# Gated convolution block, multi-head latent attention, output projection and final RMSNorm

A Trainium2 kernel in raw Bass, and a series of changes to it. Each change is traced through the code, then its result is given.

The kernel runs five hand-written engine streams that are ordered only by counted semaphores. The fp32 operands of the weight and attention products are each split into a high float32r part, which ACT copies, and a low part, which DVE or Pool gets by subtraction, and PE sums the products in PSUM. `ps` has four pairs of 2 KiB banks; in the prologue, transposed units of `x` pass through pairs 2 and 3 while the first two weight tiles accumulate in pairs 0 and 1. Weights pass through two slots, and offsets such as `lo_done`, `tile_done` and `slot_free` turn a tile number into a semaphore count. Attention then runs over four head pairs of eight steps each, with scores, exponentials, transposed probabilities and value products spread over PE, ACT, DVE and Pool.

## The inputs

The reference program's inputs, by name, type and shape:

~~~text
x: float32 [1, 1024, 1024]
positions: int32 [1, 1024]
a_norm: float32 [1, 1024]
a_w_in: float32 [1, 1024, 4096]
a_conv: float32 [1, 3, 1024]
a_w_out: float32 [1, 1024, 1024]
kv_norm: float32 [1024]
w_dkv: float32 [1024, 288]
ckv_norm: float32 [256]
w_ukv: float32 [256, 1024]
b_norm: float32 [1, 1024]
b_w_in: float32 [1, 1024, 896]
b_q_norm: float32 [1, 384]
b_w_uq: float32 [1, 384, 768]
b_w_out: float32 [1, 512, 1024]
final_norm: float32 [1024]
~~~

## The kernel

This version passes the check below. Parts that the changes do not touch are left out, as marked.

~~~python
from contextlib import ExitStack
import numpy as np
import concourse.bass as bass
from concourse import mybir
F32 = mybir.dt.float32
F32R = mybir.dt.float32r
BF16 = mybir.dt.bfloat16
I32 = mybir.dt.int32
ALU = mybir.AluOpType
ACT = mybir.ActivationFunctionType
AX_X = mybir.AxisListType.X
P = 128
S = 1024
D = 1024
KC = D // P
TB = S // P
HALF = 512
CONV_WIDTH = 3
HEADS = 8
PAIRS = HEADS // 2
NOPE, ROPE, VH = 64, 32, 64
RH = ROPE // 2
KV_RANK, Q_RANK = 256, 384
CKV, CQ = KV_RANK // P, Q_RANK // P
GC = HEADS * VH // P
SCALE = 1.0 / float(np.sqrt(np.float64(NOPE + ROPE)))
EPS = 1e-6
THETA = 10000.0
MASK = -3.0e38
ROUND = 1.5 * 2.0 ** 23
TWO_PI_A = 6.28125
TWO_PI_B = float(np.float32(2 * np.pi - TWO_PI_A))
TWO_PI_C = float(2 * np.pi - TWO_PI_A - np.float64(np.float32(2 * np.pi - TWO_PI_A)))
PI_IN = 3.1415925
C_ID, C_SEL, C_ONE, C_FREQ, C_TURN, C_PHASE, C_POW, C_MASK = 0, 128, 256, 257, 258, 259, 260, 261
C_END = C_MASK + 4 * P
G_OFF = [0, KC, 2 * KC, 3 * KC, 3 * KC + CKV, 3 * KC + CKV + CQ]
G_ROWS = G_OFF[-1] + CONV_WIDTH * KC
# ... lines 39 to 58 left out
def trunk(nc, x, positions, a_norm, a_w_in, a_conv, a_w_out, kv_norm, w_dkv, ckv_norm, w_ukv,
# ... lines 60 to 69 left out
    x2_d = nc.dram_tensor("x2_scratch", [S, D], F32, kind="Internal").ap()
    x2_d = x2_d.rearrange("(t p) d -> p t d", p=P)
    with ExitStack() as ctx:
        def sem(name):
            return ctx.enter_context(nc.semaphore(name))
        base = (nc.sbuf_base + 31) // 32 * 32
        small = [base]
        def const_sb(name, shape, dt=F32):
            n = int(np.prod(shape[1:])) * (2 if dt == BF16 else 4)
            t = nc.alloc_sbuf_tensor_at(name, shape, dt, offset=small[0])
            small[0] += (n + 31) // 32 * 32
            return t
# ... lines 82 to 95 left out
        K = 1024
        def at(name, kib, shape, dt=F32):
            return nc.alloc_sbuf_tensor_at(name, shape, dt, offset=arena + kib * K)
# ... lines 99 to 120 left out
        zc = at("zc", 112, [P, CKV + CQ, S])
        tq = [at("tq0", 132, [P, S]), at("tq1", 136, [P, S])]
        pos_i = at("pos_i", 140, [P, S], I32)
        pos_f = at("pos_f", 144, [P, S])
        turns = at("turns", 148, [P, S])
        angle = at("angle", 152, [P, S])
        acc_q = at("acc_q", 209, [P, S])
        rk_wide = at("rk_wide", 205, [P, TB, P])
        rq_wide = at("rq_wide", 209, [P, TB, P])
        zk = at("zk", 213, [2 * ROPE, S])
        ckv_h = at("ckv_h", 140, [P, CKV, S], F32R)
        ckv_l = at("ckv_l", 148, [P, CKV, S], F32R)
        cq_h = at("cq_h", 188, [P, CQ, S], F32R)
        cq_l = [at(f"cq_l{k}", o, [P, S], F32R) for k, o in enumerate((156, 205, 209))]
        x2_st = [at("x2_st0", 156, [P, D]), at("x2_st1", 188, [P, D])]
        q_h = [at("qe_h", 0, [P, S], F32R), at("qo_h", 8, [P, S], F32R)]
        q_l = [at("qe_l", 4, [P, S], F32R), at("qo_l", 12, [P, S], F32R)]
        k_h = [at("ke_h", 16, [P, S], F32R), at("ko_h", 24, [P, S], F32R)]
        k_l = [at("ke_l", 20, [P, S], F32R), at("ko_l", 28, [P, S], F32R)]
# ... lines 140 to 167 left out
        ps = ctx.enter_context(nc.psum_tensor("ps", [P, 4, 2 * HALF], F32))
# ... lines 169 to 252 left out
        N_A, N_O = 4 * KC, KC
# ... lines 254 to 256 left out
        N_B = len(b_tiles)
        E_ROPE, E_Q, E_G = CKV, CKV + 1, CKV + 1 + CQ
        LAST = B0 + N_B - 1
        Z_TILES = [0, 1, E_Q, E_Q + 1, E_Q + 2]
        def fills(n):
            rope = B0 + E_ROPE
            return 16 * (n // 2 + 1) + (32 if n >= rope and n % 2 == rope % 2 else 0)
        def lo_done(n):
            return n + 3
        def tile_done(n):
            return n + 3
        def slot_free(n):
            return n + 1
        def evacuated(n):
            return n + 5
        CONSTS = 6
        block = ctx.enter_context(nc.Block())
        @block.sync
        def _(sp):
            def load_w_in(j, t, part):
                sp.dma_start(raw[:, t % 2], w_in_d[:, :, bass.ds(j * P + (part * D - P), P)]
                             ).then_inc(s_raw[t % 2], 16)
            def rows(n, source):
                return g_rows[G_OFF[n]:G_OFF[n] + source.shape[0], :], source
# ... lines 281 to 322 left out
            def write_x2(t):
                sp.wait_ge(s_x2s, t + 1)
                sp.dma_start(x2_d[:, t, :], x2_st[t % 2][:]).then_inc(s_x2w[t % 2], 16)
            load_b(0)
            load_b(1)
            sp.wait_ge(s_tile, tile_done(B0 - 1))
            sp.dma_start(pos_i[:], positions[0:1, :].broadcast_to([P, S])).then_inc(s_pos, 16)
            for e in range(2, N_B):
# ... lines 331 to 362 left out
            for w in s_x2w:
                sp.wait_ge(w, 16 * TB // 2)
            sp.wait_ge(s_t, 20 * PAIRS)
            def write_out(t):
                sp.wait_ge(s_y, t + 1)
                sp.dma_start(out_d[:, t, :], y_out[t % 2][:]).then_inc(s_out[t % 2], 16)
# ... lines 369 to 382 left out
        STEPS = [(h, g) for h in range(2) for g in (3, 0, 2, 1)]
        UNITS = {1: (["k0"], ["k1"]), 2: (["v0"], ["qe0"]), 3: ([], ["qe1"]), 4: (["v1"], ["qo0"]),
                 5: ([], ["vt0"]), 6: (["qo1"], ["vt1"]), 7: ([], ["r0", "r1"])}
        PROJ = [u for s in range(1, 7) for part in UNITS[s] for u in part]
        ORDER = PROJ + ["r0", "r1"]
        BY_ACT = ("k0", "k1", "v0", "v1", "vt0", "vt1")
        BY_DVE = ("qe0", "qe1", "qo0", "qo1", "r0", "r1")
        PRO_BANKS = (2, 3, 4, 5)
        def units_of(step, last):
            return UNITS.get(step, ([], [])) if not last or step == 7 else ([], [])
        def pj_count(c, name):
            if c is None:
                return PROJ.index(name) + 1
            return 12 * c + (10 + ORDER.index(name) + 1)
        def pj_count_last(name):
            return 10 + 12 * (PAIRS - 1) + ("r0", "r1").index(name) + 1
        def act_count(c, name):
            return BY_ACT.index(name) + 1 if c is None else 6 * c + (6 + BY_ACT.index(name) + 1)
        SPLITS = ("ke", "qe", "ve", "ko", "vo", "qo")
        def dve_count(c, name, last=False):
            if c is None:
                return BY_DVE.index(name) + 1
            if last:
                return 4 + 6 * (PAIRS - 1) + ("r0", "r1").index(name) + 1
            return 6 * c + (4 + BY_DVE.index(name) + 1)
        def next_scores(step, last):
            if step < 7:
                return STEPS[step + 1] + (2 * (step + 1),)
            return None if last else STEPS[0] + (16,)
        def t_before(step):
            return sum(g + 1 for _, g in STEPS[:step])
        def split_done(c, what):
            return 6 * c + (SPLITS.index(what) + 1)
        @block.tensor
        def _(pe):
            def products(dst, wh, wl, xh, xl, nk, before=None, halves=(0, 1), mid=None):
                for half in halves:
                    if half == 1 and mid is not None:
# ... lines 421 to 429 left out
                return mm
            def tile(slot, pair, xh, xl, before=None, **more):
                return products(ps[:, pair], lambda k: w_h[:, slot, k, :], lambda k: w_l[:, slot, k, :],
                                lambda k, c: xh[:, k, c], lambda k, c: xl[:, k, c], KC, before,
                                **more)
            def widened(dst, wide):
                for t in range(TB):
                    mm = nc.tensor.transpose(dst[:, t * P:(t + 1) * P], wide[:, t, :], ident)
                return mm
            def square_sums(dst, of, first):
                for t in range(TB):
                    mm = nc.tensor.matmul(dst[:, first + t:first + t + 1], of[:, t * P:(t + 1) * P],
                                          ones, start=True, stop=True)
                return mm
# ... lines 444 to 448 left out
            pe.wait_ge(s_gt, 1)
            def x_units(first, last):
                for u in range(first, last):
                    half, k = u // KC, u % KC
                    bank = ps[:, 2 + u % 4 // 2, u % 2 * HALF:(u % 2 + 1) * HALF]
                    if u >= 4:
                        pe.wait_ge(s_xlo, u - 3)
                    for t in range(4):
                        if k == 0:
                            pe.wait_ge(s_x[4 * half + t], 16)
                        mm = nc.tensor.transpose(bank[:, t * P:(t + 1) * P],
                                                 x_in[:, 4 * half + t, k * P:(k + 1) * P], ident)
                    mm.then_inc(s_xtp, 1)
            def first_tiles(n, half):
                if half == 0:
                    pe.wait_ge(s_wlo, lo_done(n))
                return tile(n % 2, n, act_h, act_l, halves=(half,),
                            before=lambda k: pe.wait_ge(s_xlo, half * KC + k + 1))
            x_units(0, KC)
            first_tiles(0, 0)
            x_units(KC, KC + KC // 2)
            first_tiles(1, 0)
            x_units(KC + KC // 2, 2 * KC)
            first_tiles(0, 1).then_inc(s_tile, 1)
            first_tiles(1, 1).then_inc(s_tile, 1)
            pe.wait_ge(s_xlo, 2 * KC)
            pe.wait_ge(s_const, 16 * CONSTS)
            nc.tensor.transpose(ps[:, 2, 0:G_ROWS], g_rows[:], ident[0:G_ROWS, 0:G_ROWS]
                                ).then_inc(s_gtp, 1)
            pe.wait_ge(s_rw, 1)
            widened(ps[:, 3], r_wide).then_inc(s_rt, 1)
            pe.wait_ge(s_gt, 2)
            def a_tile(j, t):
                pe.wait_ge(s_wlo, lo_done(4 * j + t))
                pe.wait_ge(s_ev, slot_free(4 * j + t))
                tile(t % 2, t, act_h, act_l).then_inc(s_tile, 1)
            a_tile(0, 2)
            a_tile(0, 3)
            with pe.Fori(1, KC) as j:
                for t in range(4):
                    a_tile(j, t)
            def y_ready(k):
                if k in (0, KC - 1):
                    pe.wait_ge(s_ylo, KC - 1 if k == 0 else KC)
            with pe.Fori(0, KC // 2) as i:
                for t in range(2):
                    pe.wait_ge(s_wlo, lo_done(OUT0 + 2 * i + t))
                    pe.wait_ge(s_ev, evacuated(OUT0 + 2 * i + t - 2))
                    tile(t, t, y_h, y_l, y_ready).then_inc(s_tile, 1)
            def x2_ready(k):
                if k in (0, KC - 1):
                    pe.wait_ge(s_x2lo, KC - 1 if k == 0 else KC)
            def b_tile(e, mid=None):
                n = B0 + e
                pe.wait_ge(s_wlo, lo_done(n))
                if e != 2:
                    pe.wait_ge(s_ev, evacuated(n - (2 if e < 2 else 3)))
                tile(n % 2, e % 3, act_h, act_l, x2_ready if e == 0 else None, mid=mid
                     ).then_inc(s_tile, 1)
            def stream_back(t):
                if t >= 1:
                    pe.wait_ge(s_x2s, t)
                for k in range(KC):
                    mm = nc.tensor.transpose(ps[:, 3, k * P:(k + 1) * P],
                                             xt[:, k, t * P:(t + 1) * P], ident)
                mm.then_inc(s_x2t, 1)
            def q_rms():
                pe.wait_ge(s_cn, CKV)
                widened(ps[:, 3], rq_wide).then_inc(s_rt, 1)
            def rotated_key():
                pe.wait_ge(s_kr, 1)
                pe.wait_ge(s_cn, CKV + CQ)
                for half in range(2):
                    mm = nc.tensor.matmul(ps[:, 3, half * HALF:(half + 1) * HALF],
                                          cst[0:2 * ROPE, C_SEL:C_SEL + P],
                                          zk[:, half * HALF:(half + 1) * HALF], start=True, stop=True)
                mm.then_inc(s_krp, 1)
# ... lines 526 to 607 left out
            def attention(c, last):
# ... lines 609 to 631 left out
                def times_v(step):
                    h, g = STEPS[step]
                    pe.wait_ge(s_o, 8 * c + (step + 1))
                    pe.wait_ge(s_splo, split_done(c, "vo" if h else "ve"))
                    for kb in range(2 * g + 2):
                        if kb % 2 == 0:
                            pe.wait_ge(s_tl, 20 * c + (2 + t_before(step) + kb // 2 + 1))
                        for part in (pt_h[step % 2], pt_l[step % 2]):
                            mm = nc.tensor.matmul(ps[:, 3, 0:2 * P], vv[h][:, kb, :], part[:, kb, :],
# ... lines 641 to 643 left out
                def unit(name):
                    if name == "r0":
                        pe.wait_ge(s_rsw, c + 1)
                    if name == "k0" or (last and name == "r0"):
                        pe.wait_ge(s_pjv, 6 * c + 4)
                    else:
                        was = ORDER[ORDER.index(name) - 1]
                        if was in BY_ACT:
                            pe.wait_ge(s_pja, act_count(c, was))
                        else:
                            pe.wait_ge(s_pjv, dve_count(c, was, last))
                    if name == "k0":
                        pe.wait_ge(s_ulo, c + 2)
                    if name == "vt0":
                        pe.wait_ge(s_pja, act_count(c, "v1"))
                    project(name, c, 7)
                for step, (_, g) in enumerate(STEPS):
# ... lines 661 to 680 left out
            def last_products(t, half, chunks):
                rows = slice(t * P, (t + 1) * P)
                cols = slice(half * HALF, (half + 1) * HALF)
                for k in chunks:
                    for i, (a, b) in enumerate(((og_h, wb_h), (og_h, wb_l), (og_l, wb_h))):
                        mm = nc.tensor.matmul(ps[:, t % 2, cols], a[:, k, rows], b[:, k, cols],
                                              start=(k == 0 and i == 0),
                                              stop=(k == GC - 1 and i == 2))
                return mm
# ... lines 690 to 701 left out
        def _(act):
            def copy(dst, src, **more):
                return nc.scalar.activation(dst, src, ACT.Copy, **more)
            def weight_hi(n, slot):
                act.wait_ge(s_tile, slot_free(n))
                copy(w_h[:, slot], raw[:, slot]).then_inc(s_whi, 1)
            act.wait_ge(s_gtp, 1)
            copy(gt[:, 0:KC], ps[:, 2, 0:KC]).then_inc(s_gt, 1)
            def x_hi(u):
                half, k = u // KC, u % KC
                bank = ps[:, 2 + u % 4 // 2, u % 2 * HALF:(u % 2 + 1) * HALF]
                act.wait_ge(s_xtp, u + 1)
                copy(act_h[:, k, half * HALF:(half + 1) * HALF], bank).then_inc(s_xhi, 1)
            act.wait_ge(s_wg, 1)
            weight_hi(0, 0)
            for u in range(KC + KC // 2):
                x_hi(u)
            act.wait_ge(s_wg, 2)
            weight_hi(1, 1)
            for u in range(KC + KC // 2, 2 * KC):
                x_hi(u)
            for t in range(TB):
                nc.scalar.activation(junk[:, t, :], x_in[:, t, :], ACT.Square,
                                     accum_out=ssq[:, t:t + 1]).then_inc(s_xsq, 1)
            act.wait_ge(s_gtp, 2)
            copy(gt[:, KC:], ps[:, 2, KC:G_ROWS]).then_inc(s_gt, 1)
            act.wait_ge(s_rt, 1)
            copy(r_bc[:], ps[:, 3]).then_inc(s_rsb, 1)
            def gained_hi(n, slot):
                act.wait_ge(s_wg, n + 1)
                weight_hi(n, slot)
            def b_weight_hi(e):
                act.wait_ge(s_wg, N_A + 2 + e + 1)
                weight_hi(B0 + e, (B0 + e) % 2)
# ... lines 736 to 744 left out
            def stream(i, t, last):
# ... lines 746 to 752 left out
                act.wait_ge(s_ev, evacuated(2 * i + n0))
                copy(act_h[:, m, :], xt[:, m, :]).then_inc(s_x2hi, 1)
                nc.scalar.activation(sq[t][:], xt[:, m, :], ACT.Square).then_inc(s_x2sq, 1)
            with act.Fori(0, KC // 2 - 1) as i:
# ... lines 757 to 760 left out
            def staged(t):
                act.wait_ge(s_x2t, t + 1)
                if t >= 2:
                    act.wait_ge(s_x2w[t % 2], 16 * (t // 2))
                copy(x2_st[t % 2][:], ps[:, 3]).then_inc(s_x2s, 1)
            def gate_silu(z):
                act.wait_ge(s_ev, evacuated(B0 + E_G + z))
                nc.scalar.activation(gate[:, z, :], gate[:, z, :], ACT.Silu).then_inc(s_gsilu, 1)
# ... lines 769 to 803 left out
            gate_silu(2)
            act.wait_ge(s_tile, tile_done(LAST))
            act.wait_ge(s_krp, 1)
            copy(k_h[0][NOPE:P, :], ps[NOPE:P, 3]).then_inc(s_krhi, 1)
            copy(k_h[1][0:NOPE, :], ps[0:NOPE, 3]).then_inc(s_krhi, 1)
            def proj_evac(name, c):
                if name not in BY_ACT:
                    return
                half = int(name[-1])
                bank = PRO_BANKS[PROJ.index(name) % 4] if c is None else 7
                src = ps[:, bank // 2, bank % 2 * HALF:(bank % 2 + 1) * HALF]
                act.wait_ge(s_pj, pj_count(c, name))
                if c is not None and name == "k0":
                    act.wait_ge(s_splo, split_done(c, "ko"))
                if c is not None and name == "vt0":
                    act.wait_ge(s_splo, split_done(c, "vo"))
                if name[:2] == "vt":
                    dst = v_f[:, 4 * half:4 * half + 4, :].rearrange("p a b -> p (a b)")
                else:
                    dst = (k_f if name[0] == "k" else v_t)[:, half * HALF:(half + 1) * HALF]
                copy(dst, src).then_inc(s_pja, 1)
            def split_hi(what):
                odd = 1 if what[1] == "o" else 0
                rows = slice(NOPE, P) if odd else slice(0, NOPE)
                if what[0] == "q":
                    op = copy(q_h[odd][:], q_f[odd][:])
                elif what[0] == "k":
                    op = copy(k_h[odd][rows, :], k_f[rows, :])
                else:
                    op = copy(vv[odd][:, :, 0:VH], v_f[:, :, odd * VH:(odd + 1) * VH])
                op.then_inc(s_sphi, 1)
            for name in PROJ:
                proj_evac(name, None)
                if name == "k1":
                    act.wait_ge(s_pja, act_count(None, "k1"))
                    split_hi("ke")
                if name == "qe1":
                    act.wait_ge(s_pjv, dve_count(None, "qe1"))
                    split_hi("qe")
            gate_silu(3)
            def exps(number, c, step, q):
                h, g = STEPS[step % 8]
                width = (g + 1) * 2 * P
                act.wait_ge(s_mx, 16 * c + (number + 1))
                slot = 2 * (step % 2) + q
                nc.scalar.activation(prob[q][:, 0:width], ps[:, q, 0:width], ACT.Exp,
                                     bias=smaxn[:, slot:slot + 1], scale=SCALE,
                                     accum_out=rsum[:, h, 2 * g + q:2 * g + q + 1]).then_inc(s_exp, 1)
            exps(0, 0, 0, 0)
            exps(1, 0, 0, 1)
            act.wait_ge(s_pja, act_count(None, "vt1"))
            split_hi("ve")
            def attention(c, last):
                def o_low(step):
                    act.wait_ge(s_pv, 8 * c + (step + 1))
                    copy(o_lo[:], ps[VH:P, 3, 0:2 * P]).then_inc(s_om, 1)
                def og_hi(k):
                    act.wait_ge(s_og, k + 1)
                    copy(og_h[:, k, :], og[:, k, :]).then_inc(s_ogh, 1)
                for step, (h, g) in enumerate(STEPS):
                    before, after = units_of(step, last)
                    def hi(i):
                        n = t_before(step) + i
                        act.wait_ge(s_t, 20 * c + (n + 1))
                        copy(pt_h[step % 2][:, 2 * i:2 * i + 2, :].rearrange("p a b -> p (a b)"),
                             ps[:, 2, n % 2 * HALF:(n % 2 + 1) * HALF]).then_inc(s_th, 1)
                    for i in range(min(2, g + 1)):
                        hi(i)
                    for name in before:
                        proj_evac(name, c)
                    for i in range(2, g + 1):
                        hi(i)
                    if step == 0:
                        act.wait_ge(s_pja, 6 * c + 6)
                        split_hi("ko")
                        split_hi("vo")
                        if not last:
                            act.wait_ge(s_u, 192 * c + 384)
                            act.wait_ge(s_pj, 12 * c + 10)
                            copy(u_h[:], u_raw[:]).then_inc(s_uhi, 1)
                    if step == 1:
                        act.wait_ge(s_pjv, 6 * c + 4)
                        split_hi("qo")
                    if step == 3 and not last:
                        act.wait_ge(s_s, 16 * c + 8)
                        act.wait_ge(s_pja, act_count(c, "k1"))
                        split_hi("ke")
                    if step == 4 and not last:
                        act.wait_ge(s_pjv, dve_count(c, "qe1"))
                        split_hi("qe")
                    if step == 7 and not last:
                        act.wait_ge(s_pja, act_count(c, "vt1"))
                        split_hi("ve")
                    if last and 1 <= step <= GC:
                        k = step - 1
                        act.wait_ge(s_wb[k % 2], 16 * (k // 2 + 1))
                        copy(wb_h[:, k, :], wb_raw[k % 2][:]).then_inc(s_wbh, 1)
                    nxt = next_scores(step, last)
                    if nxt is not None:
                        nh, ng, number = nxt
                        act.wait_ge(s_t, 20 * c + (t_before(step) + g + 1))
                        if number == 16:
                            act.wait_ge(s_rr, c + 1)
                        exps(number, c, step + 1, 0)
                        exps(number + 1, c, step + 1, 1)
                    if last and step == 7:
                        act.wait_ge(s_s, 16 * PAIRS)
                        og_hi(0)
                    if step >= 1:
                        o_low(step - 1)
                    for name in after:
                        proj_evac(name, c)
                    if last and step == 7:
                        og_hi(1)
                    if step == 7:
                        o_low(step)
                    if last and step == 7:
                        og_hi(2)
# ... lines 922 to 925 left out
            for t in range(TB):
                for half in range(2):
# ... lines 928 to 932 left out
                    nc.scalar.activation(x3_sq[:, cols], x3[t % 2][:, cols], ACT.Square,
                                         accum_out=ssq[:, n:n + 1]).then_inc(s_x3q, 1)
        @block.gpsimd
        def _(pool):
            def rsqrt(first, n, waited):
                pool.wait_ge(s_ms, waited)
                nc.gpsimd.tensor_tensor(rms[:, first:first + n], msq[:, first:first + n],
                                        cst[:, C_POW:C_POW + 1].broadcast_to([P, n]),
                                        ALU.pow).then_inc(s_pow, 1)
            def weight_gain(n, fill, slot, gain):
                pool.wait_ge(s_raw[slot], fill)
                nc.gpsimd.tensor_tensor(raw[:, slot], raw[:, slot],
                                        gain.unsqueeze(2).broadcast_to([P, KC, P]), ALU.mult
                                        ).then_inc(s_wg, 1)
            pool.wait_ge(s_gt, 1)
            weight_gain(0, 16, 0, g_a)
            weight_gain(1, 16, 1, g_a)
            pool.wait_ge(s_const, 16 * CONSTS)
            rsqrt(0, TB, 1)
            with pool.Fori(0, KC - 1) as j:
# ... lines 953 to 955 left out
            weight_gain(N_A - 1, fills(N_A - 1), 1, g_a)
            pool.wait_ge(s_wg, N_A)
            for n in (OUT0, OUT0 + 1):
                pool.wait_ge(s_raw[n % 2], fills(n))
                pool.sem_inc(s_wg, 1)
            pool.wait_ge(s_gt, 2)
            for e in range(N_B):
                n = B0 + e
# ... lines 964 to 966 left out
            rsqrt(0, 2 * TB, 4)
            def split_lo(what, number):
                odd = 1 if what[1] == "o" else 0
                rows = slice(NOPE, P) if odd else slice(0, NOPE)
                pool.wait_ge(s_sphi, number + 1)
                if not isinstance(number, int) or number > 0:
                    pool.wait_ge(s_splo, number)
                if what[0] == "q":
                    dst, src, hi = q_l[odd][:], q_f[odd][:], q_h[odd][:]
                elif what[0] == "k":
                    dst, src, hi = k_l[odd][rows, :], k_f[rows, :], k_h[odd][rows, :]
                else:
                    dst, src = vv[odd][:, :, VH:2 * VH], v_f[:, :, odd * VH:(odd + 1) * VH]
                    hi = vv[odd][:, :, 0:VH]
                nc.gpsimd.tensor_tensor(dst, src, hi.bitcast(F32), ALU.subtract).then_inc(s_splo, 1)
            for number, what in enumerate(("ke", "qe", "ve")):
                split_lo(what, number)
            def widen(c, done):
                pool.wait_ge(s_rr, c + 1)
                pool.wait_ge(s_splo, done)
                wide = [P, TB, 2, VH]
                nc.gpsimd.tensor_tensor(
                    rs_wide[:], rrec[:].rearrange("p h t -> p t h").unsqueeze(3).broadcast_to(wide),
                    ones.unsqueeze(2).unsqueeze(3).broadcast_to(wide), ALU.mult).then_inc(s_rsw, 1)
            with pool.Fori(0, PAIRS - 1) as c:
                for number, what in enumerate(("ko", "vo", "qo", "ke", "qe")):
                    split_lo(what, 6 * c + (3 + number))
                widen(c, 6 * c + 8)
                pool.wait_ge(s_rsw, c + 1)
                split_lo("ve", 6 * c + 8)
            for number, what in enumerate(("ko", "vo", "qo")):
                split_lo(what, 6 * (PAIRS - 1) + 3 + number)
            for k in range(GC):
                pool.wait_ge(s_wbh, k + 1)
                nc.gpsimd.tensor_tensor(wb_l[:, k, :], wb_raw[k % 2][:], wb_h[:, k, :].bitcast(F32),
                                        ALU.subtract).then_inc(s_wbl, 1)
            widen(PAIRS - 1, 6 * PAIRS)
            for t in range(TB):
                pool.wait_ge(s_fms, t + 1)
                nc.gpsimd.tensor_tensor(rms[:, t:t + 1], msq[:, 1:2], cst[:, C_POW:C_POW + 1],
                                        ALU.pow).then_inc(s_fr, 1)
        @block.vector
        def _(dve):
            tt, ts, stt = nc.vector.tensor_tensor, nc.vector.tensor_scalar, nc.vector.scalar_tensor_tensor
            def weight_lo(n, slot):
                dve.wait_ge(s_whi, n + 1)
                tt(w_l[:, slot], raw[:, slot], w_h[:, slot].bitcast(F32), ALU.subtract
                   ).then_inc(s_wlo, 1)
            def mean_square(src, first, n, width):
                ts(msq[:, first:first + n], src, 1.0 / width, EPS, ALU.mult, ALU.add).then_inc(s_ms, 1)
            def widen(wide, first, waited):
                dve.wait_ge(s_pow, waited)
                nc.vector.tensor_copy(wide[:], rms[:, first:first + TB].unsqueeze(2)
                                      .broadcast_to([P, TB, P])).then_inc(s_rw, 1)
            dve.sem_inc(s_wlo, 2)
            dve.sem_inc(s_ev, 3)
            dve.sem_inc(s_tl, 2)
            dve.sem_inc(s_o, 1)
            nc.vector.memset(v[:, 0:CONV_WIDTH - 1], 0.0).then_inc(s_init, 1)
            def x_lo(u):
                half, k = u // KC, u % KC
                cols = slice(half * HALF, (half + 1) * HALF)
                bank = ps[:, 2 + u % 4 // 2, u % 2 * HALF:(u % 2 + 1) * HALF]
                dve.wait_ge(s_xhi, u + 1)
                tt(act_l[:, k, cols], bank, act_h[:, k, cols].bitcast(F32), ALU.subtract
                   ).then_inc(s_xlo, 1)
            weight_lo(0, 0)
            for u in range(KC + KC // 2):
                x_lo(u)
            weight_lo(1, 1)
            for u in range(KC + KC // 2, 2 * KC):
                x_lo(u)
            dve.wait_ge(s_xsq, TB)
            mean_square(ssq[:, 0:TB], 0, TB, D)
            dve.wait_ge(s_const, 16 * CONSTS)
            nc.vector.tensor_copy(identb[:], ident).then_inc(s_init, 1)
            nc.vector.tensor_copy(maskb[:].rearrange("p a b -> p (a b)"), cst[:, C_MASK:C_END]
                                  ).then_inc(s_init, 1)
            widen(r_wide, 0, 1)
            dve.wait_ge(s_rsb, 1)
            tt(r2_bc[:], r_bc[:], r_bc[:], ALU.mult).then_inc(s_ev, 1)
            with dve.Fori(0, KC) as j:
                dve.wait_ge(s_tile, tile_done(4 * j))
                dve.wait_ge(s_ev, evacuated(4 * j - 1))
                tt(cr[:], ps[:, 0], r2_bc[:], ALU.mult).then_inc(s_ev, 1)
                weight_lo(4 * j + 2, 0)
                dve.wait_ge(s_tile, tile_done(4 * j + 1))
                dve.wait_ge(s_ev, evacuated(4 * j))
                tt(v[:, 2:2 + S], ps[:, 1], cr[:], ALU.mult).then_inc(s_ev, 1)
                weight_lo(4 * j + 3, 1)
                dve.wait_ge(s_ev, evacuated(4 * j + 1))
                ts(cv[:], v[:, 0:S], conv_w[:, 0, bass.ds(j, 1)], None, ALU.mult).then_inc(s_cv, 1)
                for w in range(1, CONV_WIDTH):
                    dve.wait_ge(s_cv, 5 * j + w)
                    stt(cv[:], v[:, w:w + S], conv_w[:, w, bass.ds(j, 1)], cv[:], ALU.mult, ALU.add
                        ).then_inc(s_cv, 1)
                dve.wait_ge(s_tile, tile_done(4 * j + 2))
                tt(gr[:], ps[:, 2], r_bc[:], ALU.mult).then_inc(s_ev, 1)
                weight_lo(4 * j + 4, 0)
                dve.wait_ge(s_cv, 5 * j + 3)
                tt(cv[:], cv[:], r_bc[:], ALU.mult).then_inc(s_cv, 1)
                dve.wait_ge(s_silu, j + 1)
                dve.wait_ge(s_cv, 5 * j + 4)
                tt(cv[:], cv[:], sg[:], ALU.mult).then_inc(s_cv, 1)
                dve.wait_ge(s_tile, tile_done(4 * j + 3))
                dve.wait_ge(s_cv, 5 * j + 5)
                tt(cv[:], cv[:], ps[:, 3], ALU.mult).then_inc(s_ev, 1)
                weight_lo(4 * j + 5, 1)
                dve.wait_ge(s_yhi, j + 1)
                tt(y_l[:, j, :], cv[:], y_h[:, j, :].bitcast(F32), ALU.subtract).then_inc(s_ylo, 1)
            nc.vector.memset(acc[:], 0.0).then_inc(s_acc, 2)
            def stream(i, t):
# ... lines 1079 to 1081 left out
                dve.wait_ge(s_xr, m + 1)
                dve.wait_ge(s_tile, tile_done(2 * i + n0))
                tt(xt[:, m, :], xt[:, m, :], ps[:, t], ALU.add).then_inc(s_ev, 1)
                weight_lo(2 * i + n0 + 2, t)
# ... lines 1086 to 1100 left out
            def evacuate(e):
                pair = ps[:, e % 3]
                dve.wait_ge(s_tile, tile_done(B0 + e))
                if e == E_ROPE:
                    tt(zk[:], pair[0:2 * ROPE, :], r_bc[0:2 * ROPE, :], ALU.mult).then_inc(s_ev, 1)
                elif e < E_G:
                    tt(zc[:, Z_TILES.index(e), :], pair, r_bc[:], ALU.mult).then_inc(s_ev, 1)
                else:
                    tt(gate[:, e - E_G, :], pair, r_bc[:], ALU.mult).then_inc(s_ev, 1)
            def sum_squares(into, frm, squares_done):
                dve.wait_ge(s_csq, squares_done)
                if squares_done == 5:
                    dve.wait_ge(s_cacc, 2)
                tt(into[:], into[:], frm[:], ALU.add).then_inc(s_cacc, 1)
            def table_step(op):
                op.then_inc(s_tab, 1)
                table[0] += 1
                dve.wait_ge(s_tab, table[0])
            rows = slice(0, 2 * ROPE)
            freq = cst[rows, C_FREQ:C_FREQ + 1]
            def whole_turns():
                dve.wait_ge(s_pos, 16)
                table_step(nc.vector.tensor_copy(pos_f[rows, :], pos_i[rows, :]))
                table_step(ts(pos_f[rows, :], pos_f[rows, :], freq, None, ALU.mult))
                table_step(ts(turns[rows, :], pos_f[rows, :], 1 / (2 * np.pi),
                              cst[rows, C_TURN:C_TURN + 1], ALU.mult, ALU.add))
                table_step(ts(turns[rows, :], turns[rows, :], ROUND, ROUND, ALU.add, ALU.subtract))
            def reduced():
                for i, part in enumerate((TWO_PI_A, TWO_PI_B, TWO_PI_C)):
                    src = pos_f if i == 0 else angle
                    table_step(stt(angle[rows, :], turns[rows, :], -part, src[rows, :],
                                   ALU.mult, ALU.add))
                table_step(ts(angle[rows, :], angle[rows, :], cst[rows, C_PHASE:C_PHASE + 1], PI_IN,
                              ALU.add, ALU.min))
            def rotary_tables():
                dve.wait_ge(s_sin, 1)
                nc.vector.tensor_copy(tq[0][NOPE:P, :], tq[1][rows, :]).then_inc(s_tab, 1)
                nc.vector.memset(tq[0][0:NOPE, :], 1.0).then_inc(s_tab, 1)
                nc.vector.memset(tq[1][NOPE:P, :], 1.0).then_inc(s_tab, 1)
                dve.wait_ge(s_ev, evacuated(B0 + E_ROPE))
                tt(zk[:], zk[:], tq[1][rows, :], ALU.mult).then_inc(s_kr, 1)
            table = [0]
            evacuate(0)
# ... lines 1144 to 1191 left out
            def proj_evac(name, c, last=False):
                if name not in BY_DVE:
                    return
                half = int(name[-1])
                cols = slice(half * HALF, (half + 1) * HALF)
                bank = PRO_BANKS[PROJ.index(name) % 4] if c is None else 7
                src = ps[:, bank // 2, bank % 2 * HALF:(bank % 2 + 1) * HALF]
                dve.wait_ge(s_pj, pj_count_last(name) if last else pj_count(c, name))
                if name[0] == "r":
                    tt(gs[:, cols], src, gate[:, c, cols], ALU.mult).then_inc(s_pjv, 1)
                    return
                odd = 1 if name[1] == "o" else 0
                if c is not None and half == 0:
                    dve.wait_ge(s_splo, split_done(c, "qo" if odd else "qe"))
                tt(q_f[odd][:, cols], src, tq[odd][:, cols], ALU.mult).then_inc(s_pjv, 1)
            for name in PROJ:
                proj_evac(name, None)
            def row_max(number, c, step, q):
                slot = 2 * (step % 2) + q
                g = STEPS[step % 8][1]
                dve.wait_ge(s_s, 16 * c + (number + 1))
                nc.vector.reduce_max(smax[:, slot:slot + 1], ps[:, q, 0:(g + 1) * 2 * P], AX_X
                                     ).then_inc(s_mxr, 1)
                dve.wait_ge(s_mxr, 16 * c + (number + 1))
                ts(smaxn[:, slot:slot + 1], smax[:, slot:slot + 1], -SCALE, None, ALU.mult
                   ).then_inc(s_mx, 1)
            row_max(0, 0, 0, 0)
            row_max(1, 0, 0, 1)
            def attention(c, last):
                def o_add(step):
                    h, g = STEPS[step]
                    dve.wait_ge(s_om, 8 * c + (step + 1))
                    tt(o_t[h * VH:(h + 1) * VH, g * 2 * P:(g + 1) * 2 * P], ps[0:VH, 3, 0:2 * P],
                       o_lo[:], ALU.add).then_inc(s_o, 1)
                def og_lo(k):
                    dve.wait_ge(s_ogh, k + 1)
                    tt(og_l[:, k, :], og[:, k, :], og_h[:, k, :].bitcast(F32), ALU.subtract
                       ).then_inc(s_ogl, 1)
                for step, (h, g) in enumerate(STEPS):
                    nxt = next_scores(step, last)
                    before, after = units_of(step, last)
                    def lo(i):
                        n = t_before(step) + i
                        dve.wait_ge(s_th, 20 * c + (n + 1))
                        dst = pt_l[step % 2][:, 2 * i:2 * i + 2, :].rearrange("p a b -> p (a b)")
                        hi = pt_h[step % 2][:, 2 * i:2 * i + 2, :].rearrange("p a b -> p (a b)")
                        tt(dst, ps[:, 2, n % 2 * HALF:(n % 2 + 1) * HALF], hi.bitcast(F32),
                           ALU.subtract).then_inc(s_tl, 1)
                    if step == 7:
                        dve.wait_ge(s_exp, 16 * c + 16)
                        nc.vector.reciprocal(rrec[:], rsum[:]).then_inc(s_rr, 1)
                    for i in range(min(2, g + 1)):
                        lo(i)
                    if nxt is not None:
                        row_max(nxt[2], c, step + 1, 0)
                        row_max(nxt[2] + 1, c, step + 1, 1)
                    for name in before:
                        proj_evac(name, c, last)
                    for i in range(2, g + 1):
                        lo(i)
                    if step == 0 and not last:
                        dve.wait_ge(s_uhi, c + 2)
                        tt(u_l[:], u_raw[:], u_h[:].bitcast(F32), ALU.subtract).then_inc(s_ulo, 1)
                    if last and step == 7:
                        og_lo(0)
                    if step >= 1:
                        o_add(step - 1)
                    for name in after[:1]:
                        proj_evac(name, c, last)
                    if last and step == 7:
                        og_lo(1)
                    if step == 7:
                        o_add(step)
                    for name in after[1:]:
                        proj_evac(name, c, last)
                dve.wait_ge(s_pjv, dve_count(c, "r1", last))
                dve.wait_ge(s_o, 8 * c + 9)
                tt(og[:, c, :], o_t[:], gs[:], ALU.mult).then_inc(s_og, 1)
                if last:
                    og_lo(2)
                    og_lo(3)
            dve.wait_ge(s_gsilu, GC)
            with dve.Fori(0, PAIRS - 1) as c:
                attention(c, False)
            attention(PAIRS - 1, True)
            def normed(t, cols):
                dve.wait_ge(s_fr, t + 1)
                if t == 0:
                    dve.wait_ge(s_gf, 16)
                if t >= 2:
                    dve.wait_ge(s_out[t % 2], 16 * (t // 2))
                stt(y_out[t % 2][:, cols], x3[t % 2][:, cols], rms[:, t:t + 1], g_f[:, cols],
                    ALU.mult, ALU.mult).then_inc(s_y, 1)
            for t in range(TB):
                dve.wait_ge(s_x2r[t % 2], 16 * (t // 2 + 1))
# ... lines 1287 to 1304 left out
_INS = ["x", "positions", "a_norm", "a_w_in", "a_conv", "a_w_out", "kv_norm", "w_dkv", "ckv_norm",
        "w_ukv", "b_norm", "b_w_in", "b_q_norm", "b_w_uq", "b_w_out", "final_norm"]
def kernel(**inputs):
# ... lines 1308 to 1313 left out
    for name, a in given.items():
        arrays[f"in_{name}"] = a
        args.append(nc.dram_tensor(f"in_{name}", a.shape, mybir.dt.from_np(a.dtype),
                                   kind="ExternalInput").ap())
    args.append(nc.dram_tensor("out", (1, S, D), F32, kind="ExternalOutput").ap())
# ... lines 1319 to 1322 left out
~~~

## The check

Each version is built for the chip and then run in the instruction-level simulator with its race detector on. The run must end, and the outputs must be finite and agree with the reference within bounds. A version can fail by a data race (a PSUM bank conflict among them), a semaphore race, a deadlock, NaN or inf, wrong values, a read of memory that it has not written, or a refusal by the build. The simulator fills memory that was never written with NaN and refuses most reads of bytes that still belong to an earlier tile.

## Change 1, to the kernel above

~~~diff
--- before.py
+++ after.py
@@ -1031,17 +1031,19 @@
                 tt(act_l[:, k, cols], bank, act_h[:, k, cols].bitcast(F32), ALU.subtract
                    ).then_inc(s_xlo, 1)
             weight_lo(0, 0)
-            for u in range(KC + KC // 2):
+            for u in range(KC):
                 x_lo(u)
             weight_lo(1, 1)
-            for u in range(KC + KC // 2, 2 * KC):
+            for u in range(KC, KC + KC // 2):
                 x_lo(u)
-            dve.wait_ge(s_xsq, TB)
-            mean_square(ssq[:, 0:TB], 0, TB, D)
             dve.wait_ge(s_const, 16 * CONSTS)
             nc.vector.tensor_copy(identb[:], ident).then_inc(s_init, 1)
             nc.vector.tensor_copy(maskb[:].rearrange("p a b -> p (a b)"), cst[:, C_MASK:C_END]
                                   ).then_inc(s_init, 1)
+            dve.wait_ge(s_xsq, TB)
+            mean_square(ssq[:, 0:TB], 0, TB, D)
+            for u in range(KC + KC // 2, 2 * KC):
+                x_lo(u)
             widen(r_wide, 0, 1)
             dve.wait_ge(s_rsb, 1)
             tt(r2_bc[:], r_bc[:], r_bc[:], ALU.mult).then_inc(s_ev, 1)
~~~

On DVE, `weight_lo(1, 1)` moves ahead of `x_lo` units 8 to 11, and units 12 to 15 move behind the constant copies and `mean_square`. Two things are to be checked: whether ACT can raise `s_whi` and `s_xsq` using only the `x_lo` units issued before DVE waits for them, and whether each PSUM bank keeps its unit until `x_lo` reads it.

DVE issues `x_lo(0)` to `x_lo(7)` and then waits for `s_whi` 2. ACT's `weight_hi(1, 1)` stands behind `x_hi(11)`, so it needs `s_xtp` 12. PE's units 8 to 11 wait for `s_xlo` 5 to 8, and `first_tiles(0, 0)` in front of them waits for at most 8. The eight units already issued cover both, so `s_whi` reaches 2.

For `s_xsq` 8, ACT must first pass `x_hi(12)` to `x_hi(15)`, which need `s_xtp` 16. PE reaches units 12 to 15 with `s_wlo` 4 from `weight_lo(1, 1)` and `s_xlo` 9 to 12 from `x_lo(8)` to `x_lo(11)`. All of these stand ahead of DVE's wait, so no circle forms.

Unit u uses one of four banks, chosen by `u % 4`, and `pe.wait_ge(s_xlo, u - 3)` holds it until `x_lo(u - 4)` is counted; DVE's FIFO queue still runs units 0 to 15 in order. The delayed units 12 to 15 lie in `ps[:, 2]` and `ps[:, 3]`. The `g_rows` transpose and `widened` overwrite those pairs only behind `pe.wait_ge(s_xlo, 2 * KC)`, so every bank keeps its unit.

Verdict: it passes the check.

Result: the version passed the check.

## Change 2, on top of change 1

~~~diff
--- before.py
+++ after.py
@@ -714,15 +714,17 @@
                 copy(act_h[:, k, half * HALF:(half + 1) * HALF], bank).then_inc(s_xhi, 1)
             act.wait_ge(s_wg, 1)
             weight_hi(0, 0)
-            for u in range(KC + KC // 2):
+            for u in range(KC):
                 x_hi(u)
             act.wait_ge(s_wg, 2)
             weight_hi(1, 1)
-            for u in range(KC + KC // 2, 2 * KC):
+            for u in range(KC, KC + KC // 2):
                 x_hi(u)
             for t in range(TB):
                 nc.scalar.activation(junk[:, t, :], x_in[:, t, :], ACT.Square,
                                      accum_out=ssq[:, t:t + 1]).then_inc(s_xsq, 1)
+            for u in range(KC + KC // 2, 2 * KC):
+                x_hi(u)
             act.wait_ge(s_gtp, 2)
             copy(gt[:, KC:], ps[:, 2, KC:G_ROWS]).then_inc(s_gt, 1)
             act.wait_ge(s_rt, 1)
@@ -858,7 +860,7 @@
                     act.wait_ge(s_pv, 8 * c + (step + 1))
                     copy(o_lo[:], ps[VH:P, 3, 0:2 * P]).then_inc(s_om, 1)
                 def og_hi(k):
-                    act.wait_ge(s_og, k + 1)
+                    act.wait_ge(s_og, k + 2)
                     copy(og_h[:, k, :], og[:, k, :]).then_inc(s_ogh, 1)
                 for step, (h, g) in enumerate(STEPS):
                     before, after = units_of(step, last)
@@ -867,20 +869,31 @@
                         act.wait_ge(s_t, 20 * c + (n + 1))
                         copy(pt_h[step % 2][:, 2 * i:2 * i + 2, :].rearrange("p a b -> p (a b)"),
                              ps[:, 2, n % 2 * HALF:(n % 2 + 1) * HALF]).then_inc(s_th, 1)
+                    nxt = next_scores(step, last)
+                    def next_exp(q):
+                        number = nxt[2]
+                        if q == 0:
+                            act.wait_ge(s_t, 20 * c + (t_before(step) + g + 1))
+                            if number == 16:
+                                act.wait_ge(s_rr, c + 1)
+                        exps(number + q, c, step + 1, q)
                     for i in range(min(2, g + 1)):
                         hi(i)
                     for name in before:
                         proj_evac(name, c)
                     for i in range(2, g + 1):
+                        if i == 3:
+                            next_exp(0)
+                            next_exp(1)
                         hi(i)
                     if step == 0:
-                        act.wait_ge(s_pja, 6 * c + 6)
-                        split_hi("ko")
-                        split_hi("vo")
                         if not last:
                             act.wait_ge(s_u, 192 * c + 384)
                             act.wait_ge(s_pj, 12 * c + 10)
                             copy(u_h[:], u_raw[:]).then_inc(s_uhi, 1)
+                        act.wait_ge(s_pja, 6 * c + 6)
+                        split_hi("ko")
+                        split_hi("vo")
                     if step == 1:
                         act.wait_ge(s_pjv, 6 * c + 4)
                         split_hi("qo")
@@ -898,18 +911,15 @@
                         k = step - 1
                         act.wait_ge(s_wb[k % 2], 16 * (k // 2 + 1))
                         copy(wb_h[:, k, :], wb_raw[k % 2][:]).then_inc(s_wbh, 1)
-                    nxt = next_scores(step, last)
-                    if nxt is not None:
-                        nh, ng, number = nxt
-                        act.wait_ge(s_t, 20 * c + (t_before(step) + g + 1))
-                        if number == 16:
-                            act.wait_ge(s_rr, c + 1)
-                        exps(number, c, step + 1, 0)
-                        exps(number + 1, c, step + 1, 1)
+                    if nxt is not None and g != 3:
+                        next_exp(0)
+                        if step == 7:
+                            o_low(6)
+                        next_exp(1)
                     if last and step == 7:
                         act.wait_ge(s_s, 16 * PAIRS)
                         og_hi(0)
-                    if step >= 1:
+                    if 1 <= step < 7 or (last and step == 7):
                         o_low(step - 1)
                     for name in after:
                         proj_evac(name, c)
@@ -994,6 +1004,10 @@
                 widen(c, 6 * c + 8)
                 pool.wait_ge(s_rsw, c + 1)
                 split_lo("ve", 6 * c + 8)
+                pool.wait_ge(s_pjv, dve_count(c, "r1"))
+                pool.wait_ge(s_o, 8 * c + 9)
+                nc.gpsimd.tensor_tensor(og[:, c, :], o_t[:], gs[:], ALU.mult).then_inc(s_og, 1)
+                pool.wait_ge(s_og, c + 2)
             for number, what in enumerate(("ko", "vo", "qo")):
                 split_lo(what, 6 * (PAIRS - 1) + 3 + number)
             for k in range(GC):
@@ -1022,6 +1036,7 @@
             dve.sem_inc(s_ev, 3)
             dve.sem_inc(s_tl, 2)
             dve.sem_inc(s_o, 1)
+            dve.sem_inc(s_og, 1)
             nc.vector.memset(v[:, 0:CONV_WIDTH - 1], 0.0).then_inc(s_init, 1)
             def x_lo(u):
                 half, k = u // KC, u % KC
@@ -1222,6 +1237,8 @@
             def attention(c, last):
                 def o_add(step):
                     h, g = STEPS[step]
+                    if step == 0:
+                        dve.wait_ge(s_og, c + 1)
                     dve.wait_ge(s_om, 8 * c + (step + 1))
                     tt(o_t[h * VH:(h + 1) * VH, g * 2 * P:(g + 1) * 2 * P], ps[0:VH, 3, 0:2 * P],
                        o_lo[:], ALU.add).then_inc(s_o, 1)
@@ -1266,10 +1283,10 @@
                         o_add(step)
                     for name in after[1:]:
                         proj_evac(name, c, last)
-                dve.wait_ge(s_pjv, dve_count(c, "r1", last))
-                dve.wait_ge(s_o, 8 * c + 9)
-                tt(og[:, c, :], o_t[:], gs[:], ALU.mult).then_inc(s_og, 1)
                 if last:
+                    dve.wait_ge(s_pjv, dve_count(c, "r1", last))
+                    dve.wait_ge(s_o, 8 * c + 9)
+                    tt(og[:, c, :], o_t[:], gs[:], ALU.mult).then_inc(s_og, 1)
                     og_lo(2)
                     og_lo(3)
             dve.wait_ge(s_gsilu, GC)
~~~

ACT's prologue, splits and next-step exponentials are reordered, and the `og` product of all pairs but the last moves from DVE to Pool. Two things are to be checked: whether `o_t` and `gs` stay unchanged until Pool's product has read them, and whether the `s_t` and `s_mx` counts awaited before `hi(3)` can be reached without `hi(3)`.

Pool's product for pair c waits for `s_pjv` 6c + 10, through `r1`, and `s_o` 8c + 9, through the eighth `o_add`. It raises `s_og` to c + 2, because `dve.sem_inc(s_og, 1)` starts the count at 1. The next writer of `o_t` is `o_add(0)` of the following pair, whose `dve.wait_ge(s_og, c + 1)` asks there for that same count. `gs` is rewritten at step 7, behind that wait on DVE. Both inputs stay unchanged. Pool's wait ends, because the splits and the `widen` that pair c asks of Pool stand ahead of the product. `pool.wait_ge(s_og, c + 2)` also separates the product from the next `split_lo`; the Trainium skill (GPSIMD Engine Reference) says Pool program order alone is no barrier between Q7 cores.

Only steps 0 and 4 have g = 3. There `next_exp(0)` waits for `s_t` at 20c + `t_before(step)` + 4, exactly the count `hi(3)` itself waits for, so it never depended on `hi(3)`.

For `s_mx`, DVE issues both `row_max` after `lo(1)` and before `lo(2)`, an order the diff leaves alone. The `lo(0)` and `lo(1)` in front of them need `hi(0)` and `hi(1)`, already issued. The scores they read come from PE, which the diff leaves alone and which already gave them before `lo(2)` and `lo(3)`; `hi(3)` feeds `lo(3)`, which stands behind them. Both counts arrive.

Verdict: it passes the check.

Result: the version passed the check.

## Change 3, on top of change 2

~~~diff
--- before.py
+++ after.py
@@ -462,9 +462,12 @@
             def first_tiles(n, half):
                 if half == 0:
                     pe.wait_ge(s_wlo, lo_done(n))
-                return tile(n % 2, n, act_h, act_l, halves=(half,),
-                            before=lambda k: pe.wait_ge(s_xlo, half * KC + k + 1))
-            x_units(0, KC)
+                def chunk_ready(k):
+                    if (n, half) == (0, 0) and k < KC - 4:
+                        x_units(k + 4, k + 5)
+                    pe.wait_ge(s_xlo, half * KC + k + 1)
+                return tile(n % 2, n, act_h, act_l, halves=(half,), before=chunk_ready)
+            x_units(0, 4)
             first_tiles(0, 0)
             x_units(KC, KC + KC // 2)
             first_tiles(1, 0)
~~~

PE now issues `x_units` 4 to 7 one at a time inside the chunk callback of `first_tiles(0, 0)`, instead of before that tile. Two things are to be checked: whether the accumulation in `ps[:, 0]` is unaffected by transposes issued between its matmuls, and whether every `s_xlo` wait in `chunk_ready` and `x_units` depends only on units already issued.

`ps[:, 0]` is banks 0 and 1. Units 4 to 7 go to `ps[:, 2 + u % 4 // 2, ...]`, which is banks 4, 5, 6 and 7, one each. The Trainium skill (PSUM — Partial Sum Buffer) states that a first matmul clears written bits only in the 2 KiB bank that holds its output. A transpose placed between two chunks therefore leaves the bits and sums of `ps[:, 0]` alone, and the next chunk still adds.

Chunk k, for k from 0 to 3, issues unit k + 4. That unit waits for `s_xlo` (k + 4) - 3 = k + 1, the same count the chunk waits for next. Counts 1 to 4 come from units 0 to 3, which `x_units(0, 4)` issued.

Chunks 4 to 7 wait for 5 to 8, which come from units 4 to 7, issued in chunks 0 to 3. ACT runs `x_hi(0)` to `x_hi(7)` right after `weight_hi(0, 0)`, and DVE runs `x_lo(0)` to `x_lo(7)` right after `weight_lo(0, 0)`. Units 8 to 11 again ask for only 5 to 8. The test `(n, half) == (0, 0)` keeps every unit issued once, so each wait is met.

Verdict: it passes the check.

Result: the version passed the check.

## Change 4, to the kernel above

~~~diff
--- before.py
+++ after.py
@@ -477,6 +477,7 @@
                                 ).then_inc(s_gtp, 1)
             pe.wait_ge(s_rw, 1)
             widened(ps[:, 3], r_wide).then_inc(s_rt, 1)
+            first_tiles(1, 1).then_inc(s_tile, 1)
             pe.wait_ge(s_gt, 2)
             def a_tile(j, t):
                 pe.wait_ge(s_wlo, lo_done(4 * j + t))
@@ -714,7 +715,7 @@
                 copy(act_h[:, k, half * HALF:(half + 1) * HALF], bank).then_inc(s_xhi, 1)
             act.wait_ge(s_wg, 1)
             weight_hi(0, 0)
-            for u in range(KC + KC // 2):
+            for u in range(KC):
                 x_hi(u)
             act.wait_ge(s_wg, 2)
             weight_hi(1, 1)
~~~

PE issues `first_tiles(1, 1)` with an `s_tile` increment after `widened(ps[:, 3], r_wide)`, and ACT's first `x_hi` loop ends at `KC`. Two things are to be checked: whether `s_tile` matches the number of finished tiles that `tile_done` and `slot_free` assume, and whether ACT's `x_hi` loops supply every `act_h` unit and `s_xhi` count that `x_lo` awaits.

The earlier `first_tiles(1, 1).then_inc(s_tile, 1)` remains, so the second half of tile 1 is computed twice and tile 1 is counted twice. Tile 0 brings `s_tile` to 3, tile 1 to 4, and the repeat to 5. That is `tile_done(2)` and `slot_free(4)` before `a_tile(0, 2)` has run, so slot 0 weights and `ps[:, 2]` would be released early. This fault lies behind `first_tiles(1, 0)` in PE's stream, and PE does not get past that tile.

ACT's first loop now covers units 0 to 7, and its second still covers units 12 to 15. Units 8 to 11 have no `x_hi` at all. PE issues units 8 to 11 on `s_xlo` 5 to 8, so `s_xtp` stands at 12. ACT, past `weight_hi(1, 1)`, waits in `x_hi(12)` for `s_xtp` 13.

Unit 12 stands in PE's stream behind `first_tiles(1, 0)`, which waits for `s_wlo` 4 while the count is 3. The missing increment is `weight_lo(1, 1)`, which DVE holds behind `x_lo(8)`. That waits for `s_xhi` 9, while ACT has given 8 and would give the ninth only in `x_hi(12)`. The circle ACT, PE, DVE, ACT is closed: deadlock.

Verdict: it deadlocks.

Result: the version deadlocked.

~~~text
DeadlockException: Deadlock detected!
simulate(): machine quiescent with 31 timeline(s) still parked — deadlock:
  core 0 I-169: parked on SemWait { wait: SyncWait { sync_type: semaphore, id: 117, ant_name: Some("w_lo"), wait_mode: sem_ge_imm, wait_value: Some(4), wait_reg: None }, receive_overhead_ns: 0 }
  core 0 I-2945: parked on SemWait { wait: SyncWait { sync_type: semaphore, id: 121, ant_name: Some("x_transposed"), wait_mode: sem_ge_imm, wait_value: Some(13), wait_reg: None }, receive_overhead_ns: 8 }
  core 0 I-2947: parked on DeviceAcquire { device: Engine { engine: Activation, component: WAIT_STAGE }, role: OTHER, parts: DeviceParts { mask: 65535, mode: 0 } }
  core 0 I-2949: parked on DeviceAcquire { device: Engine { engine: Activation, component: WAIT_STAGE }, role: OTHER, parts: DeviceParts { mask: 65535, mode: 0 } }
[cut]
~~~
